# A change to a kernel

A Trainium2 kernel in Tile for eight cores. Each change is traced through the code before it is run; then its result is given, and at the end why.

## The inputs

From the reference program:

~~~python
D_MODEL = 2048
BATCH = 1
SEQ = 512
DEPTH = 1
N_MIXERS = 3
EPS = 1e-6
GLA_HEADS = 4
GLA_DK = D_MODEL // 2
GLA_DV = D_MODEL
GLA_HK = GLA_DK // GLA_HEADS
GLA_HV = GLA_DV // GLA_HEADS
GLA_RANK = 16
GLA_TAU = 16.0
GLA_CHUNK = 64
GLA_IN = 2 * GLA_DK + 2 * GLA_DV + GLA_RANK
POOL_WINDOWS = (2, 4, 8, 16)
POOL_GROUPS = 4
POOL_GW = D_MODEL // POOL_GROUPS
DIFF_HEADS = 8
DIFF_HD = D_MODEL // DIFF_HEADS // 2
DIFF_VD = 2 * DIFF_HD
Q_BLOCK = 128
REL_BUCKETS = 32
REL_MAX_DIST = 128
FFN_HIDDEN = ((8 * D_MODEL + 3 * 256 - 1) // (3 * 256)) * 256
N_GLA = (DEPTH + 2) // N_MIXERS
N_POOL = (DEPTH + 1) // N_MIXERS
N_DIFF = DEPTH // N_MIXERS
kernel_name = "hybrid_gla_pool_diffattn_trunk"
_drawn_inputs = setup_float32
def setup_float32(seed: int = 0) -> dict:
    key = jax.random.key(0)
    ks = jax.random.split(key, 20)
    D = D_MODEL
    nrm = jax.random.normal
    out_scale = (2 * DEPTH) ** -0.5
    return {
        "x": nrm(ks[0], (BATCH, SEQ, D), jnp.float32),
        "norm_g": 1.0 + 0.02 * nrm(ks[1], (DEPTH, 2, D), jnp.float32),
        "gla_w_in": nrm(ks[2], (N_GLA, D, GLA_IN), jnp.float32) * D ** -0.5,
        "gla_w_a2": nrm(ks[3], (N_GLA, GLA_RANK, GLA_DK), jnp.float32) * GLA_RANK ** -0.5,
        "gla_b_a": 0.1 * nrm(ks[4], (N_GLA, GLA_DK), jnp.float32),
        "gla_g_norm": 1.0 + 0.02 * nrm(ks[5], (N_GLA, GLA_HV), jnp.float32),
        "gla_w_out": nrm(ks[6], (N_GLA, GLA_DV, D), jnp.float32) * GLA_DV ** -0.5 * out_scale,
        "pool_w": nrm(ks[7], (N_POOL, POOL_GROUPS, POOL_GW, POOL_GW), jnp.float32) * POOL_GW ** -0.5,
        "pool_scale": 1.0 + 0.1 * nrm(ks[8], (N_POOL, D), jnp.float32),
        "diff_w_in": nrm(ks[9], (N_DIFF, D, 3 * D), jnp.float32) * D ** -0.5,
        "diff_q_gain": 1.0 + 0.02 * nrm(ks[10], (N_DIFF, DIFF_HD), jnp.float32),
        "diff_k_gain": 1.0 + 0.02 * nrm(ks[11], (N_DIFF, DIFF_HD), jnp.float32),
        "diff_lambda": 0.1 * nrm(ks[12], (N_DIFF, 4, DIFF_HD), jnp.float32),
        "diff_sub_gain": 1.0 + 0.02 * nrm(ks[13], (N_DIFF, DIFF_VD), jnp.float32),
        "diff_w_out": nrm(ks[14], (N_DIFF, D, D), jnp.float32) * D ** -0.5 * out_scale,
        "rel_bias": 0.5 * nrm(ks[15], (REL_BUCKETS, 2 * DIFF_HEADS), jnp.float32),
        "ffn_w_gu": nrm(ks[16], (DEPTH, D, 2 * FFN_HIDDEN), jnp.float32) * D ** -0.5,
        "ffn_w_down": nrm(ks[17], (DEPTH, FFN_HIDDEN, D), jnp.float32) * FFN_HIDDEN ** -0.5 * out_scale,
    }
def setup_float32(seed=0):
    import zlib
    import numpy as np
    out = dict(_drawn_inputs(seed))
    spreads = {}
    factors = {'norm_g': 2.774, 'gla_b_a': 3.188, 'gla_g_norm': 6.643}
    for name, (base, spread) in spreads.items():
        noise = np.random.default_rng([zlib.crc32(name.encode()), seed]).standard_normal(out[name].shape)
        drawn = base * np.exp(spread * noise) if base else spread * noise
        out[name] = __import__('jax').numpy.asarray(drawn.astype(out[name].dtype))
    for name, factor in factors.items():
        out[name] = (out[name] * factor).astype(out[name].dtype)
    return out
def setup_inputs():
    return {k: jnp.asarray(v).astype(jnp.bfloat16) for k, v in setup_float32(0).items()}
~~~

## The kernel

This version passes the check below.

~~~python
import numpy as np
import concourse.bass as bass
from concourse import mybir
from concourse.replica_groups import get_hbm_peer
BF = mybir.dt.bfloat16
F32 = mybir.dt.float32
U8 = mybir.dt.uint8
ACT = mybir.ActivationFunctionType
ALU = mybir.AluOpType
ENG = mybir.EngineType
GROUPS = [list(range(8))]
EPS = 1e-6
D = 2048
KT = 16
FH = 5632
LEVELS = (128, 64, 32, 16)
REP = "R p f -> S p R f"
def input_shard_spec():
    return {
        "x": (None, "hbm", None),
    }
def _masks():
    s = np.arange(128)[:, None]
    t = np.arange(128)[None, :]
    m = np.zeros((128, 4, 128), np.uint8)
    for i, c in enumerate((64, 32, 16)):
        m[:, i, :] = (s // (2 * c) == t // (2 * c)) & (s % (2 * c) < c) & (t % (2 * c) >= c)
    m[:, 3, :] = (s // 16 == t // 16) & (s <= t)
    return m
def kernel(tc, ins, outs):
    nc = tc.nc
    x = ins["x"][0]
    w_in = ins["gla_w_in"][0]
    out = outs[0][0]
    perm = tc.sbuf_pool(name="perm", bufs=1)
    psum = tc.psum_pool(name="psum", bufs=1)
    order = tc.manual_schedule()
    with perm as pp, psum as ps, order:
        def mm(shape=(128, 512), dt=F32, name="mm"):
            return ps.tile(list(shape), dt, name=name, tag="mm", bufs=6)
        def sm(shape, dt, name):
            return ps.tile(shape, dt, name=name, tag="sm", bufs=2)
        recent = []
        def load(out_, in_, depth=None):
            d = nc.sync.dma_start(out=out_, in_=in_)
            if depth is not None and len(recent) >= depth:
                after(d, recent[-depth])
            recent.append(d)
            return d
        def after(a, b):
            tc.add_manual_dep(a.ins, b.ins.name,
                              mybir.DependencyInfo(mybir.DependencyClass.Sync, mybir.DependencyReason.DATA),
                              reason="dma order")
        with tc.sbuf_pool(name="ph1", bufs=1) as p1:
            xn = [p1.tile([128, 1024], BF, name=f"xn{j}", tag="kb2", bufs=4) for j in range(4)]
            rows = p1.tile([16, 128], BF, name="rows")
            def xload(j):
                c, i = divmod(j, 2)
                eng = nc.scalar if j == 2 else nc.sync
                eng.dma_start(out=xn[j][:], in_=x[i * 128:(i + 1) * 128, c * 1024:(c + 1) * 1024])
            xload(0)
            xload(1)
            identf = pp.tile([128, 128], F32, name="identf")
            identb = pp.tile([128, 128], BF, name="identb")
            onesf = pp.tile([128, 256], F32, name="onesf")
            nc.scalar.dma_start(out=rows[0:16, :], in_=ins["norm_g"][0, 0, :].rearrange("(k p) -> k p", p=128))
            nc.gpsimd.memset(onesf[:, 0:128], 1.0)
            nc.gpsimd.affine_select(out=identf[:], in_=onesf[:, 0:128], pattern=[[-1, 128]], compare_op=ALU.is_equal,
                                    fill=0.0, base=0, channel_multiplier=1)
            xload(2)
            warm = pp.tile([128, 512], BF, name="warm")
            nc.vector.memset(warm[:], 0.0)
            nc.vector.tensor_copy(identb[:], identf[:])
            pid = nc.sync.partition_id()
            h = nc.sync.snap(pid // 2)
            pidg = nc.gpsimd.partition_id()
            half = nc.gpsimd.snap(pidg % 2)
            peer = nc.gpsimd.snap((pidg + 1) % 2 + (pidg // 2) * 2)
            onesb = pp.tile([128, 128], BF, name="onesb")
            mhalf = pp.tile([128, 2], F32, name="mhalf")
            masks = pp.tile([128, 4, 128], U8, name="masks")
            cols = pp.tile([128, 16], F32, name="cols")
            colp = pp.tile([128, 8], F32, name="colp")
            wo = pp.tile([128, KT, 256], BF, name="wo")
            gua = pp.tile([128, KT, 2, 384], BF, name="gua")
            xr = pp.tile([128, 2, 512], BF, name="xr")
            x1h = pp.tile([128, 2, 2, 256], BF, name="x1h")
            oT = [[pp.tile([128, 8, 256], BF, name=f"oT{i}{c}") for c in range(2)] for i in range(2)]
            h2 = [[pp.tile([128, 8, 256], BF, name=f"h2_{i}{b}") for b in range(2)] for i in range(2)]
            sg = [pp.tile([128, 8, 2], F32, name=f"sg{i}") for i in range(2)]
            xT = p1.tile([128, KT, 256], BF, name="xT")
            wk = p1.tile([128, KT, 256], BF, name="wk")
            wq = p1.tile([128, KT, 256], BF, name="wq")
            wv = p1.tile([128, KT, 512], BF, name="wv")
            wr = p1.tile([128, KT, 512], BF, name="wr")
            wa = p1.tile([128, KT, 16], BF, name="wa")
            wa2 = p1.tile([16, 256], BF, name="wa2")
            rowp = p1.tile([8, 128], BF, name="rowp")
            xs = p1.tile([128, 512], BF, name="xs")
            S_rx = p1.tile([128, 1024], BF, name="S_rx")
            shared = [S_rx[:], xr[:]] + [t[:] for g in oT for t in g] + [t[:] for g in h2 for t in g] + [t[:] for t in sg]
            entry = tc.collective(replica_groups=GROUPS, shared_outs=shared, sems=8)
            cc = entry.__enter__()
            mkt = nc.inline_tensor(_masks(), name="c_masks")
            wiv = w_in.rearrange("(k p) c -> p k c", p=128)
            def wload(dst, base, n, parts):
                s = KT // parts
                for j in range(parts):
                    load(dst[:, j * s:(j + 1) * s, :], wiv[:, j * s:(j + 1) * s, bass.ds(base, n)])
            for q in range(4):
                load(wk[:, 4 * q:4 * q + 4, :], wiv[:, 4 * q:4 * q + 4, bass.ds(h * 256 + 1024, 256)])
                if q == 0:
                    xload(3)
            load(wa[:], wiv[:, :, 6144:6160])
            for b in range(2):
                nc.sync.dma_start(out=rowp[b:b + 1, :], in_=ins["norm_g"][0, 1:2, bass.ds(b * 1024 + pid * 128, 128)])
            nc.sync.dma_start(out=rowp[2:4, :], in_=ins["gla_b_a"][0, bass.ds(h * 256, 256)].rearrange("(k p) -> k p", p=128))
            nc.sync.dma_start(out=rowp[4:8, :], in_=ins["gla_g_norm"][0, :].rearrange("(k p) -> k p", p=128))
            nc.sync.dma_start(out=wa2[:], in_=ins["gla_w_a2"][0, :, bass.ds(h * 256, 256)])
            wload(wv, h * 512 + 2048, 512, 8)
            wload(wq, h * 256, 256, 2)
            for c in range(2):
                for j in range(2):
                    load(wr[:, 8 * j:8 * j + 8, c * 256:(c + 1) * 256],
                         wiv[:, 8 * j:8 * j + 8, bass.ds(h * 512 + 4096 + c * 256, 256)])
                if c == 0:
                    nc.sync.dma_start(out=masks[:], in_=mkt[:, :, :])
            wov = ins["gla_w_out"][0].rearrange("(k p) c -> p k c", p=128)
            guv = ins["ffn_w_gu"][0].rearrange("(k p) c -> p k c", p=128)
            def guload(dst, c0, n, js=range(4), first=None, gs=(0, 1)):
                for j in js:
                    for g in gs:
                        ks = slice(4 * j, 4 * j + 4)
                        d = load(dst[:, ks, g, :], guv[:, ks, bass.ds(pid * 704 + g * FH + c0, n)], 3)
                        if first is not None:
                            after(d, first)
                            first = None
            def load_rest(first):
                for j in range(2):
                    for b in range(2):
                        d = load(wo[:, 8 * j:8 * j + 8, b * 128:(b + 1) * 128],
                             wov[:, 8 * j:8 * j + 8, bass.ds(b * 1024 + pid * 128, 128)], 2)
                        if j == 0 and b == 1:
                            after(d, first)
                guload(gua, 0, 384, range(2))
                guload(gua, 0, 384, (2,), gs=(0,))
            nc.vector.memset(onesb[:], 1.0)
            nc.gpsimd.memset(onesf[:, 128:256], 1.0)
            nc.gpsimd.memset(mhalf[:], -0.5)
            c01 = p1.tile([128, 2], F32, name="c01")
            nc.gpsimd.memset(c01[:, 0:1], 0.0)
            nc.gpsimd.memset(c01[:, 1:2], 1.0)
            m01 = p1.tile([128, 1], F32, name="m01")
            nc.gpsimd.tensor_copy(m01[:], c01[:, bass.ds(half, 1)])
            scT = [p1.tile([128, 128], BF, name=f"scT{i}") for i in range(2)]
            for i in range(2):
                nc.gpsimd.memset(scT[i][:], 0.0)
            pw = mm(name="pw")
            for _ in range(5):
                nc.tensor.matmul(pw[:], warm[:, 0:128], warm[:], start=True, stop=True)
            E = p1.tile([128, 8, 512], BF, name="E")
            ssq = p1.tile([128, 4], F32, name="ssq")
            rstd = p1.tile([128, 2], F32, name="rstd")
            def square(j):
                nc.scalar.activation(E[:, 2 * j:2 * j + 2, :].rearrange("p a b -> p (a b)"), xn[j][:], ACT.Square,
                                     scale=D ** -0.5, accum_out=ssq[:, j:j + 1])
            def flip(j):
                c, i = divmod(j, 2)
                pt = [mm((128, n, 128), BF, "pt") for n in (5, 3)]
                for k in range(8):
                    nc.tensor.transpose(pt[k // 5][:, k % 5, :], xn[j][:, k * 128:(k + 1) * 128], identb[:])
                nc.vector.tensor_tensor(xT[:, 8 * c:8 * c + 5, i * 128:(i + 1) * 128], pt[0][:],
                                        cols[:, 8 * c:8 * c + 5].unsqueeze(2).to_broadcast([128, 5, 128]), ALU.mult)
                for k in range(5, 8):
                    nc.scalar.activation(xT[:, 8 * c + k, i * 128:(i + 1) * 128], pt[1][:, k - 5, :], ACT.Copy,
                                         scale=cols[:, 8 * c + k:8 * c + k + 1])
            def key(j, k0):
                for k in range(k0, k0 + 4):
                    nc.tensor.matmul(pk[j][:], wk[:, k, j * 128:(j + 1) * 128], xT[:, k, :],
                                     start=(k == 0), stop=(k == KT - 1))
            pc = sm([128, 16], BF, "pc")
            nc.tensor.transpose(pc[:], rows[:], identb[0:16, 0:16])
            nc.vector.tensor_copy(cols[:, 0:16], pc[:])
            square(0)
            flip(0)
            flip(1)
            flip(2)
            pk = [mm((128, 256), F32, "pk") for _ in range(2)]
            key(0, 0)
            key(1, 0)
            flip(3)
            square(1)
            square(2)
            nc.vector.scalar_tensor_tensor(E[:, 6:8, :].rearrange("p a b -> p (a b)"), xn[3][:], 1.0 / D, xn[3][:],
                                           ALU.mult, ALU.mult, accum_out=ssq[:, 3:4])
            for q in range(1, 4):
                for j in range(2):
                    key(j, 4 * q)
            nc.vector.tensor_tensor(rstd[:], ssq[:, 0:2], ssq[:, 2:4], ALU.add)
            nc.vector.tensor_scalar(rstd[:], rstd[:], EPS, None, ALU.add)
            nc.gpsimd.tensor_tensor(rstd[:], rstd[:], mhalf[:, 0:2], ALU.pow)
            for b in range(2):
                for i in range(2):
                    at = i * 256 + b * 128
                    nc.gpsimd.tensor_copy(xs[:, at:at + 128], xn[2 * b + i][:, bass.ds(peer * 128, 128)])
                    nc.gpsimd.tensor_copy(xr[:, bass.ds(half, 1), at:at + 128].rearrange("p o c -> p (o c)"),
                                          xn[2 * b + i][:, bass.ds(pidg * 128, 128)])
            dg = p1.tile([128, 2, 2, 128], BF, name="dg")
            rbc = p1.tile([128, 256], F32, name="rbc")
            pa = sm([128, 2, 16], F32, "pa")
            for i in range(2):
                for k in range(KT):
                    nc.tensor.matmul(pa[:, i, :], xT[:, k, i * 128:(i + 1) * 128], wa[:, k, :],
                                     start=(k == 0), stop=(k == KT - 1))
            alt = p1.tile([128, 2, 16], BF, name="alt")
            for i in range(2):
                nc.vector.tensor_scalar(alt[:, i, :], pa[:, i, :], rstd[:, i:i + 1], None, ALU.mult)
            def jit(t):
                return t.rearrange("p (i j t) -> p j i t", i=2, j=2)
            def role(t, c, u):
                return t.rearrange("p (J u c) -> p J u c", u=2, c=c)[:, :, u, :]
            kb = p1.tile([128, 512], BF, name="kb")
            qb = p1.tile([128, 512], BF, name="qb")
            vb = p1.tile([128, 2, 512], BF, name="vb", tag="kb2", bufs=4)
            QK = [p1.tile([128, 512], BF, name=f"QK{li}") for li in range(4)]
            Qd = p1.tile([128, 512], BF, name="Qd")
            Kd = p1.tile([128, 512], BF, name="Kd")
            qin = p1.tile([128, 512], BF, name="qin")
            kdec = p1.tile([128, 512], BF, name="kdec")
            pz = [sm([128, 256], F32, "pz") for _ in range(2)]
            za = p1.tile([128, 2, 256], F32, name="za")
            t1 = p1.tile([128, 2, 256], F32, name="t1")
            bS = p1.tile([128, 2, 256], F32, name="bS")
            blast = p1.tile([128, 2], F32, name="blast")
            bflat = bS[:].rearrange("p j t -> p (j t)")
            def value(i, k0, k1):
                for k in range(k0, k1):
                    nc.tensor.matmul(pv[i][:], xT[:, k, i * 128:(i + 1) * 128], wv[:, k, :],
                                     start=(k == 0), stop=(k == KT - 1))
            def value_out(i):
                nc.scalar.activation(vb[:, i, :], pv[i][:], ACT.Copy, scale=rstd[:, i:i + 1])
            pv = [mm(name="pv") for _ in range(2)]
            value(0, 0, 2)
            value(1, 0, 2)
            pal = sm([16, 256], BF, "pal")
            for i in range(2):
                nc.tensor.transpose(pal[:, i * 128:(i + 1) * 128], alt[:, i, :], identb[:])
            alr = p1.tile([16, 256], BF, name="alr")
            nc.vector.tensor_copy(alr[:], pal[:])
            pc2 = sm([128, 8], BF, "pc2")
            nc.tensor.transpose(pc2[:], rowp[:], identb[0:8, 0:8])
            nc.vector.tensor_copy(colp[:], pc2[:])
            value(0, 2, 4)
            for j in range(2):
                nc.tensor.matmul(pz[j][:], wa2[:, j * 128:(j + 1) * 128], alr[:], start=True, stop=True)
            for j in range(2):
                nc.vector.tensor_scalar(t1[:, 1 - j, :], pz[1 - j][:], colp[:, 3 - j:4 - j], 0.0, ALU.add, ALU.min)
                nc.scalar.activation(za[:, j, :], pz[j][:], ACT.Abs, bias=colp[:, 2 + j:3 + j])
            nc.scalar.activation(za[:], za[:], ACT.Exp, scale=-1.0)
            nc.scalar.activation(za[:], za[:], ACT.Ln, bias=1.0)
            dum = p1.tile([128, 1], F32, name="dum")
            nc.scalar.activation(dum[:], onesf[:, 0:1], ACT.Exp)
            for i in range(2):
                nc.vector.tensor_scalar(dg[:, 0, i, :], identf[:], rstd[:, i:i + 1], None, ALU.mult)
                nc.vector.scalar_tensor_tensor(dg[:, 1, i, :], identf[:], rstd[:, i:i + 1], dg[:, 0, i, :],
                                               ALU.mult, ALU.subtract)
            value(1, 2, 4)
            for k in (4, 6):
                value(0, k, k + 2)
                value(1, k, k + 2)
            prb = mm((128, 256), F32, "prb")
            for e in range(2):
                nc.tensor.matmul(prb[:], onesb[:], dg[:, e, :, :], start=(e == 0), stop=(e == 1))
            nc.vector.tensor_copy(rbc[:], prb[:])
            nc.vector.scalar_tensor_tensor(t1[:], t1[:], -160.0, za[:], ALU.max, ALU.subtract)
            for j in range(2):
                nc.vector.tensor_tensor_scan(bS[:, j, :], onesf[:], t1[:, j, :], 0.0, ALU.mult, ALU.add)
            nc.vector.tensor_scalar(blast[:], bS[:, :, 255], 1.0 / 16, None, ALU.mult)
            for j in range(2):
                nc.vector.tensor_tensor(jit(kb[:])[:, j, :, :], pk[j][:].rearrange("p (i t) -> p i t", i=2),
                                        rbc[:].rearrange("p (i t) -> p i t", i=2), ALU.mult)
            for k in range(8, KT, 2):
                value(0, k, k + 2)
                value(1, k, k + 2)
            def fac(n, src, scale):
                nc.scalar.activation(jit(E[:, n, :]), src.rearrange("p (j i t) -> p j i t", j=2, i=2), ACT.Exp, scale=scale)
            for j in range(2):
                nc.scalar.activation(jit(E[:, 7, :])[:, j, :, :], bS[:, j, :].rearrange("p (i t) -> p i t", i=2), ACT.Exp,
                                     scale=-1.0 / 16, bias=blast[:, j:j + 1])
            nc.vector.tensor_tensor(kdec[:], kb[:], E[:, 7, :], ALU.mult)
            dl = p1.tile([128, 512], F32, name="dl", tag="dl", bufs=3)
            bv = bflat.rearrange("p (J c) -> p J c", c=16)
            nc.vector.tensor_tensor(dl[:].rearrange("p (J c) -> p J c", c=16), bv,
                                    bv[:, :, 7:8].to_broadcast([128, 32, 16]), ALU.subtract)
            value_out(0)
            value_out(1)
            fac(4, dl[:], 1.0 / 16)
            fac(5, dl[:], -1.0 / 16)
            def level(li, pool=True):
                c = LEVELS[li]
                dl = p1.tile([128, 512], F32, name="dl", tag="dl", bufs=3)
                bv = bflat.rearrange("p (J u c) -> p J u c", u=2, c=c)
                dv = dl[:].rearrange("p (J u c) -> p J u c", u=2, c=c)
                nJ = 256 // c
                ref = bv[:, :, 0, c - 1:c].to_broadcast([128, nJ, c])
                nc.vector.tensor_tensor(dv[:, :, 0, :], ref, bv[:, :, 0, :], ALU.subtract)
                nc.vector.tensor_tensor(dv[:, :, 1, :], bv[:, :, 1, :], ref, ALU.subtract)
                fac(li, dl[:], 1.0 / 16)
                if pool:
                    key_role(li)
            def key_role(li):
                c = LEVELS[li]
                if li:
                    nc.gpsimd.tensor_tensor(role(QK[li][:], c, 0), role(kb[:], c, 0), role(E[:, li, :], c, 0), ALU.mult)
                else:
                    nc.gpsimd.tensor_tensor(QK[0][:, 0:256], kb[:, 0:256], E[:, 0, 0:256], ALU.mult)
            def query(i, hooks=()):
                pq = mm((128, 2, 128), F32, "pq")
                for j in range(2):
                    for k in range(KT):
                        nc.tensor.matmul(pq[:, j, :], wq[:, k, j * 128:(j + 1) * 128], xT[:, k, i * 128:(i + 1) * 128],
                                         start=(k == 0), stop=(k == KT - 1))
                        for hj, hk, fn in hooks:
                            if (hj, hk) == (j, k):
                                fn()
                return pq
            def query_ev(i, pq):
                sl = slice(i * 256, (i + 1) * 256)
                nc.vector.scalar_tensor_tensor(
                    qb[:, sl].rearrange("p (j t) -> p j t", j=2), pq[:], 1.0 / 16,
                    rbc[:, i * 128:(i + 1) * 128].unsqueeze(1).to_broadcast([128, 2, 128]), ALU.mult, ALU.mult)
                nc.vector.tensor_tensor(Qd[:, sl], qb[:, sl], E[:, 4, sl], ALU.mult)
                for li in (3, 2, 1):
                    c = LEVELS[li]
                    nc.vector.tensor_tensor(role(QK[li][:, sl], c, 1), role(qb[:, sl], c, 1),
                                            role(E[:, li, sl], c, 1), ALU.mult)
            def query_in(i):
                sl = slice(i * 256, (i + 1) * 256)
                if i == 1:
                    nc.vector.tensor_tensor(QK[0][:, sl], qb[:, sl], E[:, 0, sl], ALU.mult)
                nc.vector.tensor_tensor(qin[:, sl], qb[:, sl], E[:, 6, sl], ALU.mult)
            rg = [p1.tile([128, 512], BF, name=f"rg{i}") for i in range(2)]
            def gate(i, v0, v1, hooks=()):
                n = v1 - v0
                pr = mm((128, n, 128), F32, "pr")
                for v in range(v0, v1):
                    for k in range(KT):
                        nc.tensor.matmul(pr[:, v - v0, :], wr[:, k, v * 128:(v + 1) * 128], xT[:, k, i * 128:(i + 1) * 128],
                                         start=(k == 0), stop=(k == KT - 1))
                        for hv, hk, fn in hooks:
                            if (hv, hk) == (v, k):
                                fn()
                rt = p1.tile([128, 512], F32, name="rt", tag="rt", bufs=2)
                nc.vector.tensor_tensor(rt[:, 0:n * 128].rearrange("p (v t) -> p v t", v=n), pr[:],
                                        rbc[:, i * 128:(i + 1) * 128].unsqueeze(1).to_broadcast([128, n, 128]), ALU.mult)
                nc.scalar.activation(rg[i][:, v0 * 128:v1 * 128], rt[:, 0:n * 128], ACT.Silu)
            def scores(i):
                pS = sm([128, 4, 128], F32, "psc")
                for li in range(4):
                    for j in range(2):
                        sl = slice(i * 256 + j * 128, i * 256 + (j + 1) * 128)
                        L, R = (QK[li + 1], QK[li + 1]) if li < 3 else (Kd, Qd)
                        nc.tensor.matmul(pS[:, li, :], L[:, sl], R[:, sl], start=(j == 0), stop=(j == 1))
                nc.vector.tensor_copy(scT[i][0:64, 64:128], pS[0:64, 0, 64:128])
                for li in range(1, 4):
                    nc.vector.copy_predicated(scT[i][:], masks[:, li, :], pS[:, li, :])
            scX = p1.tile([128, 128], BF, name="scX")
            def cross_mm():
                pX = mm((128, 128), F32, "pX")
                for j in range(2):
                    nc.tensor.matmul(pX[:], QK[0][:, j * 128:(j + 1) * 128], QK[0][:, 256 + j * 128:256 + (j + 1) * 128],
                                     start=(j == 0), stop=(j == 1))
                return pX
            def cross_ev(pX):
                nc.scalar.copy(scX[:], pX[:])
            S_in = p1.tile([128, 1024], BF, name="S_in", tag="kb2", bufs=4)
            def mix(i):
                po = mm((128, 4, 128), F32, "po")
                for v in range(4):
                    vs = slice(v * 128, (v + 1) * 128)
                    nc.tensor.matmul(po[:, v, :], vb[:, i, vs], scT[i][:], start=True, stop=False)
                    if i == 1:
                        nc.tensor.matmul(po[:, v, :], vb[:, 0, vs], scX[:], start=False, stop=False)
                    for j in range(2):
                        nc.tensor.matmul(po[:, v, :], S_in[:, j * 512 + v * 128:j * 512 + (v + 1) * 128],
                                         qin[:, i * 256 + j * 128:i * 256 + (j + 1) * 128], start=False, stop=(j == 1))
                sq = p1.tile([128, 512], BF, name="sq", tag="sq", bufs=2)
                nc.scalar.activation(sq[:], po[:].rearrange("p v t -> p (v t)"), ACT.Square, scale=512 ** -0.5)
                return po, sq
            rso = p1.tile([128, 2], F32, name="rso")
            pbc = [None, None]
            def norm(i, sq):
                pn = sm([128, 1], F32, "pn")
                for v in range(4):
                    nc.tensor.matmul(pn[:], sq[:, v * 128:(v + 1) * 128], onesb[:, 0:1], start=(v == 0), stop=(v == 3))
                nc.vector.tensor_scalar(rso[:, i:i + 1], pn[:], EPS, None, ALU.add)
                nc.gpsimd.tensor_tensor(rso[:, i:i + 1], rso[:, i:i + 1], mhalf[:, 0:1], ALU.pow)
            def spread(i):
                dg3 = p1.tile([128, 2, 128], BF, name="dg3", tag="dg3", bufs=2)
                nc.vector.tensor_scalar(dg3[:, 0, :], identf[:], rso[:, i:i + 1], None, ALU.mult)
                nc.vector.scalar_tensor_tensor(dg3[:, 1, :], identf[:], rso[:, i:i + 1], dg3[:, 0, :], ALU.mult, ALU.subtract)
                return dg3
            def spread_mm(i, dg3):
                pbc[i] = sm([128, 128], F32, "pbc")
                for e in range(2):
                    nc.tensor.matmul(pbc[i][:], onesb[:], dg3[:, e, :], start=(e == 0), stop=(e == 1))
            S_own = p1.tile([128, 1024], BF, name="S_own", tag="kb2", bufs=4)
            pay1 = p1.tile([128, 1024], BF, name="pay1", tag="kb2", bufs=4)
            payA, payB = pay1[:, 0:512], pay1[:, 512:1024]
            kdT = p1.tile([128, 2, 2, 128], BF, name="kdT")
            pSs = []
            def flip_keys():
                pkt = sm([128, 2, 2, 128], BF, "pkt")
                for i in range(2):
                    for j in range(2):
                        nc.tensor.transpose(pkt[:, i, j, :], kdec[:, i * 256 + j * 128:i * 256 + (j + 1) * 128], identb[:])
                nc.vector.tensor_copy(kdT[:], pkt[:])
            def own_state():
                for j in range(2):
                    pS = mm(name="pS")
                    for i in range(2):
                        nc.tensor.matmul(pS[:], kdT[:, i, j, :], vb[:, i, :], start=(i == 0), stop=(i == 1))
                    pSs.append(pS)
            pq0 = query(0, ((0, 3, flip_keys), (1, 3, own_state)))
            level(3)
            nc.scalar.copy(S_own[:, 0:512], pSs[0][:])
            level(2, False)
            nc.vector.tensor_tensor(Kd[:], kb[:], E[:, 5, :], ALU.mult)
            level(1, False)
            last = nc.vector.tensor_copy(S_own[:, 512:1024], pSs[1][:])
            load_rest(last)
            for arm in tc.SwitchCoreId([ENG.Pool], n=128):
                nbr = get_hbm_peer(arm.pa)
                to = dict(pid=nbr.peer_pid, routing_id=nbr.peer_routing_id, dma_engine_mask=nbr.peer_dma_mask)
                cc.remote_dma(S_rx[:], S_own[:], remote_sem=cc.sems[0], **to)
                cc.remote_dma(xr[:, arm.logical % 2, :], xs[:], remote_sem=cc.sems[0], **to)
            cc.wait_inc(cc.sems[0], 32, acquire=[xr[:], S_rx[:]])
            key_role(2)
            key_role(1)
            fac(6, bflat, 1.0 / 16)
            query_ev(0, pq0)
            level(0)
            query_in(0)
            if True:
                pend = {}
                def send(dst, src, sem, done=True):
                    n = cc.remote_dma_broadcast_einops(dst, src, remote_sem=cc.sems[sem], repeat=REP)
                    tot, outs_ = pend.get(sem, (0, []))
                    pend[sem] = (tot + n, outs_ + [dst])
                    if done:
                        cc.wait_inc(cc.sems[sem], pend[sem][0], acquire=pend[sem][1])
                gate(0, 0, 2)
                scores(0)
                nc.vector.tensor_scalar(S_in[:], S_rx[:], m01[:, 0:1], None, ALU.mult)
                pq1 = query(1)
                poA, sqA = mix(0)
                tt = [p1.tile([128, 512], BF, name=f"tt{i}") for i in range(2)]
                pay = (payA, payB)
                po = [poA, None]
                query_ev(1, pq1)
                query_in(1)
                def part(i, c):
                    cs = slice(c * 256, (c + 1) * 256)
                    nc.vector.tensor_tensor(tt[i][:, cs], po[i][:, 2 * c:2 * c + 2, :].rearrange("p v t -> p (v t)"),
                                            rg[i][:, cs], ALU.mult)
                def sendo(i, c):
                    cs = slice(c * 256, (c + 1) * 256)
                    d = nc.vector.tensor_tensor(pay[i][:, cs].rearrange("p (v t) -> p v t", v=2),
                                            tt[i][:, cs].rearrange("p (v t) -> p v t", v=2),
                                            pbc[i][:].unsqueeze(1).to_broadcast([128, 2, 128]), ALU.mult)
                    send(oT[i][c][:], pay[i][:, cs], 7 if (i, c) == (0, 1) else 1 + i + c)
                    return d
                def donorm(i, sq):
                    norm(i, sq)
                    part(i, 0)
                dgA, dgB = [], []
                gate(0, 2, 4, [(2, 12, lambda: donorm(0, sqA)), (3, 15, lambda: dgA.append(spread(0)))])
                pX = cross_mm()
                spread_mm(0, dgA[0])
                sendo(0, 0)
                part(0, 1)
                sendo(0, 1)
                cross_ev(pX)
                scores(1)
                gate(1, 0, 2)
                pyA, pyB = ([mm((128, 256), F32, "py") for _ in range(2)] for _ in range(2))
                def resid(py, i):
                    for b in range(2):
                        for u in range(2):
                            nc.tensor.matmul(py[b][:, u * 128:(u + 1) * 128],
                                             xr[:, u, i * 256 + b * 128:i * 256 + (b + 1) * 128], identb[:],
                                             start=(u == 0), stop=False)
                resid(pyA, 0)
                resid(pyB, 1)
                po[1], sqB = mix(1)
                for v in range(4):
                    wv4 = wo[:].rearrange("p (h v) c -> p h v c", v=4)[:, :, v, :]
                    nc.vector.tensor_scalar(wv4, wv4, colp[:, 4 + v:5 + v], None, ALU.mult)
                gate(1, 2, 4, [(2, 12, lambda: donorm(1, sqB)), (3, 15, lambda: dgB.append(spread(1)))])
                def outk(py, i, ks, blk, last):
                    for n, k in enumerate(ks):
                        hh, v = divmod(k, 4)
                        rhs = oT[i][v // 2][:, 2 * hh:2 * hh + 2, (v % 2) * 128:(v % 2 + 1) * 128]
                        nc.tensor.matmul(py[blk][:], wo[:, k, blk * 128:(blk + 1) * 128], rhs,
                                         start=False, stop=(last and n == len(ks) - 1))
                pay2 = [pp.tile([128, 2, 256], BF, name=f"pay2_{i}") for i in range(2)]
                spay = [pp.tile([128, 2], F32, name=f"spay{i}") for i in range(2)]
                sq2 = [pp.tile([128, 2, 256], BF, name=f"sq2_{i}") for i in range(2)]
                def finish_blk(py, i, b):
                    d = nc.scalar.activation(pay2[i][:, b, :], py[b][:], ACT.Copy, scale=colp[:, b:b + 1])
                    send(h2[i][b][:], pay2[i][:, b, :], 6 if i else 4 + b, done=(i, b) == (0, 0))
                    nc.scalar.activation(sq2[i][:, b, :], py[b][:], ACT.Square, scale=D ** -0.5)
                    nc.vector.tensor_copy(x1h[:, b, i, :], py[b][:])
                    return d
                def ssq2(i):
                    pq2 = sm([128, 2], F32, "pq2")
                    for u in range(2):
                        for b in range(2):
                            nc.tensor.matmul(pq2[:, u:u + 1], sq2[i][:, b, u * 128:(u + 1) * 128], onesb[:, 0:1],
                                             start=(b == 0), stop=(b == 1))
                    nc.vector.tensor_copy(spay[i][:], pq2[:])
                    send(sg[i][:], spay[i][:], 5 + i)
                allk = list(range(KT))
                k1 = [k for k in allk if k % 4 < 2]
                k2 = [k for k in allk if k % 4 >= 2]
                outk(pyA, 0, k1[:4], 0, False)
                spread_mm(1, dgB[0])
                sendo(1, 0)
                part(1, 1)
                sendo(1, 1)
                outk(pyA, 0, k1[4:], 0, False)
                outk(pyA, 0, k2, 0, True)
                guload(gua, 0, 384, (2,), finish_blk(pyA, 0, 0), gs=(1,))
                outk(pyA, 0, k1 + k2, 1, True)
                guload(gua, 0, 384, (3,), finish_blk(pyA, 0, 1))
                k1 = [k for k in allk if k % 4 < 2]
                k2 = [k for k in allk if k % 4 >= 2]
                outk(pyB, 1, k1, 0, False)
                ssq2(0)
                outk(pyB, 1, k1, 1, False)
                outk(pyB, 1, k2, 0, True)
                finish_blk(pyB, 1, 0)
                outk(pyB, 1, k2, 1, True)
                wlast = finish_blk(pyB, 1, 1)
                rb = []
                dg2 = [pp.tile([128, 2, 2, 128], BF, name=f"dg2_{i}") for i in range(2)]
                def stat2(i):
                    st = pp.tile([128, 2], F32, name=f"st{i}")
                    nc.vector.tensor_reduce(st[:], sg[i][:].rearrange("p r u -> p u r"), axis=mybir.AxisListType.X, op=ALU.add)
                    nc.vector.tensor_scalar(st[:], st[:], EPS, None, ALU.add)
                    nc.gpsimd.tensor_tensor(st[:], st[:], mhalf[:, 0:2], ALU.pow)
                    for u in range(2):
                        nc.vector.tensor_scalar(dg2[i][:, 0, u, :], identf[:], st[:, u:u + 1], None, ALU.mult)
                        nc.vector.scalar_tensor_tensor(dg2[i][:, 1, u, :], identf[:], st[:, u:u + 1], dg2[i][:, 0, u, :],
                                                       ALU.mult, ALU.subtract)
                def rms2(i):
                    prb = sm([128, 256], F32, "prb2")
                    for e in range(2):
                        nc.tensor.matmul(prb[:], onesb[:], dg2[i][:, e, :, :], start=(e == 0), stop=(e == 1))
                    r2 = pp.tile([128, 256], F32, name=f"r2_{i}")
                    nc.scalar.copy(r2[:], prb[:])
                    rb.append(r2)
                def proj2(i, ws, hook=None):
                    pg = [mm(name="pg") for _ in ws]
                    for par in range(2):
                        for n, w in enumerate(ws):
                            for r in range(8):
                                nc.tensor.matmul(pg[n][:, 0:256], w(8 * par + r), h2[i][par][:, r, :],
                                                 start=(par == 0 and r == 0), stop=(par == 1 and r == 7))
                            if hook and par == 0 and n == len(ws) - 1:
                                hook()
                    return pg
                def wsel(m, g):
                    if m < 3:
                        return lambda k: gua[:, k, g, m * 128:(m + 1) * 128]
                    if m < 5:
                        return lambda k: gub[:, k, g, (m - 3) * 128:(m - 2) * 128]
                    return lambda k: gut[:, k, :]
                first = proj2(0, [wsel(0, 0), wsel(0, 1), wsel(1, 0), wsel(1, 1)], lambda: ssq2(1))
                stat2(0)
                rms2(0)
            entry.__exit__(None, None, None)
        with tc.sbuf_pool(name="ph2", bufs=1, reuse_waits="tile") as p2:
            wd = p2.tile([128, 44, 256], BF, name="wd")
            gub = p2.tile([128, KT, 2, 320], BF, name="gub")
            gut = p2.tile([128, KT, 128], BF, name="gut")
            GRP = ((0, 1), (2, 3), (4,))
            actg = [[p2.tile([128, 8, 256 * len(g)], BF, name=f"ag{i}_{gi}") for gi, g in enumerate(GRP)] for i in range(2)]
            tailg = [p2.tile([128, 8, 256], BF, name=f"tg{i}") for i in range(2)]
            ogat = [p2.tile([128, 2, 8, 128], BF, name=f"og{T}") for T in range(4)]
            wdv = ins["ffn_w_down"][0]
            guload(gub, 384, 320, range(4), wlast)
            tr = wdv.rearrange("(r q) c -> q r c", r=8)
            for b in range(2):
                cb = slice(b * 128, (b + 1) * 128)
                wb = bass.ds(b * 1024 + pid * 128, 128)
                for r in range(8):
                    load(wd[:, r * 5:(r + 1) * 5, cb], wdv[r * 704:r * 704 + 640, wb].rearrange("(k p) c -> p k c", p=128), 4)
                for g in range(2):
                    load(wd[64 * g:64 * g + 64, 40:44, cb], tr[640:704, 4 * g:4 * g + 4, wb], 4)
            shared = [t[:] for g in actg for t in g] + [t[0:64, :, :] for t in tailg] + [t[:] for t in ogat]
            with tc.collective(replica_groups=GROUPS, shared_outs=shared, sems=8) as cc:
                pend.clear()
                def glu(i, dst, g, u, n):
                    g1 = p2.tile([128, 256], F32, name="g1", tag="g1", bufs=2)
                    s1 = p2.tile([128, 256], F32, name="s1", tag="s1", bufs=2)
                    s2 = p2.tile([128, 256], F32, name="s2", tag="s2", bufs=2)
                    nc.vector.tensor_tensor(g1[0:n, :], g, rb[i][0:n, :], ALU.mult)
                    nc.scalar.activation(s1[0:n, :], g1[0:n, :], ACT.Silu)
                    nc.vector.tensor_tensor(s2[0:n, :], s1[0:n, :], rb[i][0:n, :], ALU.mult)
                    nc.vector.tensor_tensor(dst, u, s2[0:n, :], ALU.mult)
                for i in range(2):
                    for gi, g in enumerate(GRP):
                        ap = p2.tile([128, 512], BF, name="ap", tag="ap", bufs=2)
                        for q, m in enumerate(g):
                            if i == 0 and m < 2:
                                pg, pu = first[2 * m:2 * m + 2]
                            else:
                                pg, pu = proj2(i, [wsel(m, 0), wsel(m, 1)])
                            glu(i, ap[:, q * 256:(q + 1) * 256], pg[:, 0:256], pu[:, 0:256], 128)
                            if i == 0 and m == 3:
                                for gg in range(2):
                                    nc.vector.tensor_copy(gut[:, :, gg * 64:(gg + 1) * 64], gub[:, :, gg, 256:320])
                            if i == 0 and m == 2:
                                stat2(1)
                            if i == 0 and m == 3:
                                rms2(1)
                        send(actg[i][gi][:], ap[:, 0:256 * len(g)], i, done=False)
                    (pm,) = proj2(i, [wsel(5, 0)])
                    ut = p2.tile([64, 256], F32, name="ut", tag="ut", bufs=2)
                    nc.scalar.copy(ut[:], pm[64:128, 0:256])
                    tl = p2.tile([64, 256], BF, name="tl", tag="tl", bufs=2)
                    glu(i, tl[:], pm[0:64, 0:256], ut[:], 64)
                    send(tailg[i][0:64, :, :], tl[:], i)
                    nc.sync.dma_start(out=tailg[i][64:128, 0:4, :], in_=tailg[i][0:64, 4:8, :])
                def store(T, b):
                    bs = slice(0, 2) if b is None else slice(b, b + 1)
                    nc.sync.dma_start(out=out[T * 128:T * 128 + 128, bs.start * 1024:bs.stop * 1024],
                                      in_=ogat[T][:, bs, :, :].rearrange("p b r c -> p (b r c)"))
                for T in (0, 2, 1, 3):
                    hf, i = divmod(T, 2)
                    for b in range(2):
                        c0 = b * 128
                        py = mm((128, 128), F32, "pd")
                        nc.tensor.matmul(py[:], x1h[:, b, i, hf * 128:(hf + 1) * 128], identb[:], start=True, stop=False)
                        for gi, g in enumerate(GRP):
                            for qq, m in enumerate(g):
                                for r in range(8):
                                    nc.tensor.matmul(py[:], actg[i][gi][:, r, qq * 256 + hf * 128:qq * 256 + (hf + 1) * 128],
                                                     wd[:, r * 5 + m, c0:c0 + 128], start=False, stop=False)
                        for c in range(4):
                            nc.tensor.matmul(py[:], tailg[i][:, c, hf * 128:(hf + 1) * 128], wd[:, 40 + c, c0:c0 + 128],
                                             start=False, stop=(c == 3))
                        ob = p2.tile([128, 128], BF, name="ob", tag="ob", bufs=4)
                        nc.vector.tensor_copy(ob[:], py[:])
                        send(ogat[T][:, b, :, :], ob[:], 2 if T % 2 == 0 else 3 + b + T - 1, done=(T, b) not in ((0, 0), (0, 1), (2, 0)))
                        if (T, b) == (2, 1):
                            store(0, None)
                            store(2, None)
                        elif T % 2:
                            store(T, b)
~~~

## The check

Each version is built for the chip and then run in the instruction-level simulator with its race detector on. The run must end, and the outputs must be finite and agree with the reference within bounds. A version can fail by a data race, a semaphore race, a deadlock, NaN or inf, wrong values, a read of memory that it has not written, or a refusal by the build. The simulator fills memory that was never written with NaN and refuses most reads of bytes that still belong to an earlier tile. Tile gives a tile its slot at its first write; tiles of one tag take their slots in the order in which the code first writes them, while other ready work may be reordered; a deadlock over slots is found when the kernel is built.

## Change 1, to the kernel above

~~~diff
--- before.py
+++ after.py
@@ -147,11 +147,6 @@
             nc.vector.memset(onesb[:], 1.0)
             nc.gpsimd.memset(onesf[:, 128:256], 1.0)
             nc.gpsimd.memset(mhalf[:], -0.5)
-            c01 = p1.tile([128, 2], F32, name="c01")
-            nc.gpsimd.memset(c01[:, 0:1], 0.0)
-            nc.gpsimd.memset(c01[:, 1:2], 1.0)
-            m01 = p1.tile([128, 1], F32, name="m01")
-            nc.gpsimd.tensor_copy(m01[:], c01[:, bass.ds(half, 1)])
             scT = [p1.tile([128, 128], BF, name=f"scT{i}") for i in range(2)]
             for i in range(2):
                 nc.gpsimd.memset(scT[i][:], 0.0)
@@ -205,6 +200,8 @@
                     nc.gpsimd.tensor_copy(xs[:, at:at + 128], xn[2 * b + i][:, bass.ds(peer * 128, 128)])
                     nc.gpsimd.tensor_copy(xr[:, bass.ds(half, 1), at:at + 128].rearrange("p o c -> p (o c)"),
                                           xn[2 * b + i][:, bass.ds(pidg * 128, 128)])
+            S_own = p1.tile([128, 1024], BF, name="S_own", tag="kb2", bufs=4)
+            nc.gpsimd.memset(S_own[:], 0.0)
             dg = p1.tile([128, 2, 2, 128], BF, name="dg")
             rbc = p1.tile([128, 256], F32, name="rbc")
             pa = sm([128, 2, 16], F32, "pa")
@@ -304,10 +301,11 @@
                 nJ = 256 // c
                 ref = bv[:, :, 0, c - 1:c].to_broadcast([128, nJ, c])
                 nc.vector.tensor_tensor(dv[:, :, 0, :], ref, bv[:, :, 0, :], ALU.subtract)
-                nc.vector.tensor_tensor(dv[:, :, 1, :], bv[:, :, 1, :], ref, ALU.subtract)
+                d = nc.vector.tensor_tensor(dv[:, :, 1, :], bv[:, :, 1, :], ref, ALU.subtract)
                 fac(li, dl[:], 1.0 / 16)
                 if pool:
                     key_role(li)
+                return d
             def key_role(li):
                 c = LEVELS[li]
                 if li:
@@ -373,17 +371,18 @@
                 return pX
             def cross_ev(pX):
                 nc.scalar.copy(scX[:], pX[:])
-            S_in = p1.tile([128, 1024], BF, name="S_in", tag="kb2", bufs=4)
             def mix(i):
                 po = mm((128, 4, 128), F32, "po")
-                for v in range(4):
-                    vs = slice(v * 128, (v + 1) * 128)
-                    nc.tensor.matmul(po[:, v, :], vb[:, i, vs], scT[i][:], start=True, stop=False)
-                    if i == 1:
-                        nc.tensor.matmul(po[:, v, :], vb[:, 0, vs], scX[:], start=False, stop=False)
-                    for j in range(2):
-                        nc.tensor.matmul(po[:, v, :], S_in[:, j * 512 + v * 128:j * 512 + (v + 1) * 128],
-                                         qin[:, i * 256 + j * 128:i * 256 + (j + 1) * 128], start=False, stop=(j == 1))
+                for arm in tc.SwitchCoreId([ENG.PE], n=128):
+                    carry = arm.logical % 2 == 1
+                    for v in range(4):
+                        vs = slice(v * 128, (v + 1) * 128)
+                        nc.tensor.matmul(po[:, v, :], vb[:, i, vs], scT[i][:], start=True, stop=(i == 0 and not carry))
+                        if i == 1:
+                            nc.tensor.matmul(po[:, v, :], vb[:, 0, vs], scX[:], start=False, stop=not carry)
+                        for j in range(2 if carry else 0):
+                            nc.tensor.matmul(po[:, v, :], S_rx[:, j * 512 + v * 128:j * 512 + (v + 1) * 128],
+                                             qin[:, i * 256 + j * 128:i * 256 + (j + 1) * 128], start=False, stop=(j == 1))
                 sq = p1.tile([128, 512], BF, name="sq", tag="sq", bufs=2)
                 nc.scalar.activation(sq[:], po[:].rearrange("p v t -> p (v t)"), ACT.Square, scale=512 ** -0.5)
                 return po, sq
@@ -404,7 +403,6 @@
                 pbc[i] = sm([128, 128], F32, "pbc")
                 for e in range(2):
                     nc.tensor.matmul(pbc[i][:], onesb[:], dg3[:, e, :], start=(e == 0), stop=(e == 1))
-            S_own = p1.tile([128, 1024], BF, name="S_own", tag="kb2", bufs=4)
             pay1 = p1.tile([128, 1024], BF, name="pay1", tag="kb2", bufs=4)
             payA, payB = pay1[:, 0:512], pay1[:, 512:1024]
             kdT = p1.tile([128, 2, 2, 128], BF, name="kdT")
@@ -416,19 +414,21 @@
                         nc.tensor.transpose(pkt[:, i, j, :], kdec[:, i * 256 + j * 128:i * 256 + (j + 1) * 128], identb[:])
                 nc.vector.tensor_copy(kdT[:], pkt[:])
             def own_state():
-                for j in range(2):
-                    pS = mm(name="pS")
-                    for i in range(2):
-                        nc.tensor.matmul(pS[:], kdT[:, i, j, :], vb[:, i, :], start=(i == 0), stop=(i == 1))
-                    pSs.append(pS)
+                pSs.extend(mm(name="pS") for _ in range(2))
+                for arm in tc.SwitchCoreId([ENG.PE], n=128):
+                    if arm.logical % 2 == 0:
+                        for j in range(2):
+                            for i in range(2):
+                                nc.tensor.matmul(pSs[j][:], kdT[:, i, j, :], vb[:, i, :], start=(i == 0), stop=(i == 1))
             pq0 = query(0, ((0, 3, flip_keys), (1, 3, own_state)))
             level(3)
-            nc.scalar.copy(S_own[:, 0:512], pSs[0][:])
             level(2, False)
             nc.vector.tensor_tensor(Kd[:], kb[:], E[:, 5, :], ALU.mult)
-            level(1, False)
-            last = nc.vector.tensor_copy(S_own[:, 512:1024], pSs[1][:])
-            load_rest(last)
+            load_rest(level(1, False))
+            for arm in tc.SwitchCoreId([ENG.Activation, ENG.DVE], n=128):
+                if arm.logical % 2 == 0:
+                    nc.scalar.copy(S_own[:, 0:512], pSs[0][:])
+                    nc.vector.tensor_copy(S_own[:, 512:1024], pSs[1][:])
             for arm in tc.SwitchCoreId([ENG.Pool], n=128):
                 nbr = get_hbm_peer(arm.pa)
                 to = dict(pid=nbr.peer_pid, routing_id=nbr.peer_routing_id, dma_engine_mask=nbr.peer_dma_mask)
@@ -450,9 +450,7 @@
                     if done:
                         cc.wait_inc(cc.sems[sem], pend[sem][0], acquire=pend[sem][1])
                 gate(0, 0, 2)
-                scores(0)
-                nc.vector.tensor_scalar(S_in[:], S_rx[:], m01[:, 0:1], None, ALU.mult)
-                pq1 = query(1)
+                pq1 = query(1, ((0, 15, lambda: scores(0)),))
                 poA, sqA = mix(0)
                 tt = [p1.tile([128, 512], BF, name=f"tt{i}") for i in range(2)]
                 pay = (payA, payB)
~~~

### Trace

1. The hunks, in order.
 - Setup: `c01`, `m01`, two GpSimd memsets and a GpSimd copy go.
 - After the `xs`/`xr` copies: `S_own` (tag `kb2`) is declared and zeroed on GpSimd.
 - `level`: returns its second DVE subtract.
 - `mix`: `S_in` (tag `kb2`) goes. The matmuls into `po` move into PE arms, which read `S_rx` directly on odd cores only.
 - The old `S_own` declaration goes.
 - `own_state`: both `pS` tiles (PSUM tag `mm`) are made first, and only even arms write them.
 - The two `S_own` copies move into ACT/DVE arms, even only. `load_rest` now takes the `level(1, False)` result.
 - `scores(0)` becomes a hook in `query(1)` at (0, 15), and the `S_in` multiply goes.

2. Removed names. `m01` was read only by the removed `S_in` multiply, and `c01` only by the `m01` copy. `half` still serves `xr[:, bass.ds(half, 1), ...]`. `S_in` was read only in `mix`. No dangling name remains.

3. `kb2` slots. Each tile is 1024 bf16, 2048 bytes per partition, and there are four slots. The old first writes ran xn0 to xn3, vb, S_own, S_in, pay1. The new ones run xn0 to xn3, S_own, vb, pay1. Can the memset wait for something later than itself? Its slot needs an xn tile released. All xn readers (`square`, `flip`, the `scalar_tensor_tensor` on xn3, the GpSimd copies) are written before the memset. vb then needs a second xn slot and pay1 a third, also finished. Seven tiles over four slots need no release of S_own, vb or pay1, so no slot cycle forms.

4. GpSimd neighbours. The memset follows the `xs`/`xr` copies and stands before `key_role` and the Pool arms. Its operand is bf16 in SBUF, legal for that engine. The Trainium skill's GPSIMD page warns that consecutive Pool instructions are not a barrier between the Q7 cores. Here the memset touches only S_own; the reuse of an xn slot is a tile dependency which Tile turns into a wait where required, and each core works on its own 16 partitions for both instructions.

5. Who writes S_own before the send? On an even core the memset covers all 1024 columns. Then `nc.scalar.copy(S_own[:, 0:512], pSs[0][:])` and `nc.vector.tensor_copy(S_own[:, 512:1024], pSs[1][:])` replace both halves. On an odd core the zeros stay. `cc.remote_dma(S_rx[:], S_own[:], ...)` runs in every Pool arm, so both directions carry initialized bytes. The copies are traced writes to the tile that the send reads, so the send depends on them as well as on the memset.

6. pSs on odd cores. No odd matmul writes the two banks; does an odd instruction read them? The only readers are the two copies under `if arm.logical % 2 == 0`, the same condition as the writers. No unwritten PSUM is read. On even cores each j runs i = 0 with start and i = 1 with stop, 512 fp32 columns, 2048 bytes, exactly one bank per tile.

7. PSUM rotation. `own_state` fires at (1, 3) of `query(0)` with `pq0` open in its own bank. The `mm` order stays pq0, pS0, pS1, pr, pq1, po. The pS release moves from around `level(3)` to after `level(1)`, still ahead of `gate(0, 0, 2)`. Six slots hold exactly those six, and the pv, pk and prb tiles before them have finished readers. No wait points forward.

8. Arms executed by only one parity: can a consumer wait for an increment that the other parity skips? PE arms are empty on odd cores in `own_state`, and the ACT/DVE arms are empty there too. Tile supplies all semaphores and treats a conditional as a discrete unit. The internals of `SwitchCoreId` with unequal arms are not printed; the printed code writes no hand-made semaphore that one arm could miss. `cc.sems[0]` is still raised by both remote DMAs in all arms, 16 each, matching `wait_inc(cc.sems[0], 32, ...)`.

9. `load_rest`. `level(1, False)` returns a DVE instruction outside any arm, so `after(d, first)` adds an edge to an ordinary instruction. That subtract depends on `bS` and a `dl` slot, neither on a sync load behind it. The dropped edge to the S_own copy was a throttle: the destinations `wo` and `gua` do not overlap S_own. This closes.

10. `mix` by hand. Even, i = 0: one matmul per v, start and stop both true. Even, i = 1: vb1 by scT1 starts, vb0 by scX stops. Odd, i = 0: the scT matmul starts, S_rx columns v*128 and 512 + v*128 follow, and j = 1 stops. Odd, i = 1: scT, scX, then two. The four v groups share a bank, and each start clears its has_written bits, but each v has finished by then, so no later add is lost.

11. Values. Formerly `S_in` was S_rx times 0 on even cores and times 1 on odd. Omitting the product on even and using S_rx as it is on odd gives the same sums. The parity agrees: the kernel itself pairs `half = pidg % 2` with `xr[:, arm.logical % 2, :]`. The odd core receives the even peer's state, which is the first half of the sequence.

12. Arrival of S_rx. `cc.wait_inc(cc.sems[0], 32, acquire=[xr[:], S_rx[:]])` stands before `mix`, and S_rx is now named in a PE read instead of a DVE read. The acquire covers it, as it covers the PE reads of `xr` in `resid`. On reuse of ph1 space, the S_rx readers in `mix(1)` are traced accesses, and the even core also consumes the same wait through `xr`.

13. The hook at (0, 15). Column group j = 0 of pq1 has issued its stop; j = 1 has not begun. `scores` writes `psc` in tag `sm`, another bank. Its inputs `QK[1..3]`, `Kd` and `Qd` for i = 0 come from `key_role` and `query_ev(0, pq0)`, all earlier. For QK[3] the key half was made by `level(3)`. scT[0] is complete before `mix(0)`.

14. Forecast. No certain fault emerged. The riskiest accesses are PE reading `S_rx` inside an arm and Pool sending S_own after conditional writers. The acquire line closes the first; the full memset with the matching parity conditions closes the second. What remains is how the builder handles unequal arms, which the printed lines do not show. The version is expected to pass.

Verdict before the run: it passes the check (chance of passing: 77 in 100).

### Result

The version passed the check.

## Why change 1 passed

A near version read memory that it had not written, or went out of bounds:

~~~text
concourse.bass_interp.WorkerFailure: Worker process crashed during simulation: 2 (exit code 1), 4 (exit code 1), 6 (exit code 1), 8 (exit code 1)
Worker 2 raised RuntimeError: Attempt to read data for psum tensor pS_472 (id: 23) accessed memory that's potentially conflicting with
- pt_256 (line 40, id: 11)
- prb_403 (line 40, id: 20)
~~~

From that version to this one:

~~~diff
--- before.py
+++ after.py
@@ -201,4 +201,6 @@
                     nc.gpsimd.tensor_copy(xr[:, bass.ds(half, 1), at:at + 128].rearrange("p o c -> p (o c)"),
                                           xn[2 * b + i][:, bass.ds(pidg * 128, 128)])
+            S_own = p1.tile([128, 1024], BF, name="S_own", tag="kb2", bufs=4)
+            nc.gpsimd.memset(S_own[:], 0.0)
             dg = p1.tile([128, 2, 2, 128], BF, name="dg")
             rbc = p1.tile([128, 256], F32, name="rbc")
@@ -300,8 +302,9 @@
                 ref = bv[:, :, 0, c - 1:c].to_broadcast([128, nJ, c])
                 nc.vector.tensor_tensor(dv[:, :, 0, :], ref, bv[:, :, 0, :], ALU.subtract)
-                nc.vector.tensor_tensor(dv[:, :, 1, :], bv[:, :, 1, :], ref, ALU.subtract)
+                d = nc.vector.tensor_tensor(dv[:, :, 1, :], bv[:, :, 1, :], ref, ALU.subtract)
                 fac(li, dl[:], 1.0 / 16)
                 if pool:
                     key_role(li)
+                return d
             def key_role(li):
                 c = LEVELS[li]
@@ -401,5 +404,4 @@
                 for e in range(2):
                     nc.tensor.matmul(pbc[i][:], onesb[:], dg3[:, e, :], start=(e == 0), stop=(e == 1))
-            S_own = p1.tile([128, 1024], BF, name="S_own", tag="kb2", bufs=4)
             pay1 = p1.tile([128, 1024], BF, name="pay1", tag="kb2", bufs=4)
             payA, payB = pay1[:, 0:512], pay1[:, 512:1024]
@@ -421,10 +423,11 @@
             pq0 = query(0, ((0, 3, flip_keys), (1, 3, own_state)))
             level(3)
-            nc.scalar.copy(S_own[:, 0:512], pSs[0][:])
             level(2, False)
             nc.vector.tensor_tensor(Kd[:], kb[:], E[:, 5, :], ALU.mult)
-            level(1, False)
-            last = nc.vector.tensor_copy(S_own[:, 512:1024], pSs[1][:])
-            load_rest(last)
+            load_rest(level(1, False))
+            for arm in tc.SwitchCoreId([ENG.Activation, ENG.DVE], n=128):
+                if arm.logical % 2 == 0:
+                    nc.scalar.copy(S_own[:, 0:512], pSs[0][:])
+                    nc.vector.tensor_copy(S_own[:, 512:1024], pSs[1][:])
             for arm in tc.SwitchCoreId([ENG.Pool], n=128):
                 nbr = get_hbm_peer(arm.pa)
~~~

The near version broke on a read of `pSs` on a core that never computes them. `own_state`, which the lines that differ leave alone, issues the `pS` matmuls only under `if arm.logical % 2 == 0` in both versions.

In the near version `nc.scalar.copy(S_own[:, 0:512], pSs[0][:])` and `nc.vector.tensor_copy(S_own[:, 512:1024], pSs[1][:])` stood outside any arm. A core that skipped the matmuls therefore copied from banks still holding earlier `mm` tiles. The message says so: `pS_472` conflicts with `pt_256` and `prb_403`. Only workers 2, 4, 6 and 8 crashed, four of eight. Counted from 1, these are likely the odd cores. It names the tensor but not the instruction; the first copy is likely the one that stopped.

This version puts both copies under the same parity test as the matmuls. The Pool arms still send `S_own` on every core, so skipping the copies alone would leave the source unwritten on odd cores (not run). `nc.gpsimd.memset(S_own[:], 0.0)` writes all 1024 columns there first. The zeros land in even cores' `S_rx`, which `mix` does not read on even cores. Odd cores read the real state, after the count announced with `acquire=[xr[:], S_rx[:]]`.

The deciding rule comes from the check and the message: most reads of bytes that still belong to an earlier tile are refused, and the copy's read of `pSs` is one of them.

On a chip. No chip run of this version is shown, and a pass in the simulator leaves that open.

The trace in hindsight. The forecast was right. Step 6 decided it, by matching the parity of the `pSs` readers to their writers; step 5 added the zeros that odd cores send.

Step 7 is false in "The pS release moves from around `level(3)` to after `level(1)`": that holds for `pSs[0]` only. The copy of `pSs[1]` already followed `level(1, False)`.

Step 13 is false in deriving `Kd` from `key_role` and `query_ev(0, pq0)`. It comes from `nc.vector.tensor_tensor(Kd[:], kb[:], E[:, 5, :], ALU.mult)`, also earlier.

Step 8 left open how `SwitchCoreId` treats arms that are empty on one parity; the pass settles that for the build and simulator.

To carry over. When a producer moves into per-core arms, check that every core that reads its PSUM tile also writes it first. Check too that any buffer which all cores still send is written on the cores that skip the work.
